# A change to a kernel

A Trainium2 kernel in Tile. Each change is traced through the code before it is run; then its result is given, and at the end why.

## The inputs

From the reference program:

~~~python
D_MODEL = 2048
BATCH = 1
SEQ = 512
DEPTH = 1
CHUNK = 64
N_MIXERS = 2
EPS = 1e-6
SSM_EXPAND = 2
D_INNER = SSM_EXPAND * D_MODEL
SSM_HEADDIM = 64
SSM_HEADS = D_INNER // SSM_HEADDIM
SSM_GROUPS = 8
SSM_HEADS_PER_GROUP = SSM_HEADS // SSM_GROUPS
SSM_STATE = 128
SSM_CONV = 4
SSD_CHUNK = CHUNK
CONV_DIM = D_INNER + 2 * SSM_GROUPS * SSM_STATE
SSM_IN = D_INNER + CONV_DIM + SSM_HEADS
DT_MIN = 1e-3
DT_MAX = 1e-1
POOL_EXPAND = 2
D_POOL = POOL_EXPAND * D_MODEL
POOL_WINDOWS = (2, 4, 8, 16)
POOL_GROUPS = len(POOL_WINDOWS)
POOL_GROUP_DIM = D_POOL // POOL_GROUPS
kernel_name = "hybrid_ssd_multiscale_pool_trunk"
_drawn_inputs = setup_inputs
def setup_inputs(seed: int = 0) -> dict:
    key = jax.random.key(seed)
    ks = jax.random.split(key, 20)
    n_a = (DEPTH + N_MIXERS - 1) // N_MIXERS
    n_b = DEPTH // N_MIXERS
    f32 = jnp.float32
    x = jax.random.normal(ks[0], (BATCH, SEQ, D_MODEL), f32)
    ln_g = 1.0 + 0.05 * jax.random.normal(ks[1], (DEPTH, D_MODEL), f32)
    final_g = 1.0 + 0.05 * jax.random.normal(ks[2], (D_MODEL,), f32)
    ssm_w_in = jax.random.normal(ks[3], (n_a, D_MODEL, SSM_IN), f32) * D_MODEL ** -0.5
    ssm_conv_w = jax.random.normal(ks[4], (n_a, SSM_CONV, CONV_DIM), f32) * SSM_CONV ** -0.5
    ssm_conv_b = 0.01 * jax.random.normal(ks[5], (n_a, CONV_DIM), f32)
    u_dt = jax.random.uniform(ks[6], (n_a, SSM_HEADS), f32)
    dt0 = jnp.exp(u_dt * (np.log(DT_MAX) - np.log(DT_MIN)) + np.log(DT_MIN))
    ssm_dt_bias = dt0 + jnp.log(-jnp.expm1(-dt0))
    ssm_a_log = jnp.log(jax.random.uniform(ks[7], (n_a, SSM_HEADS), f32, 1.0, 16.0))
    ssm_d = 1.0 + 0.1 * jax.random.normal(ks[8], (n_a, SSM_HEADS), f32)
    ssm_norm_g = 1.0 + 0.05 * jax.random.normal(ks[9], (n_a, D_INNER), f32)
    ssm_w_out = jax.random.normal(ks[10], (n_a, D_INNER, D_MODEL), f32) * D_INNER ** -0.5
    pool_w_in = jax.random.normal(ks[11], (n_b, D_MODEL, 2 * D_POOL), f32) * D_MODEL ** -0.5
    pool_w_group = jax.random.normal(ks[12], (n_b, POOL_GROUPS, POOL_GROUP_DIM, POOL_GROUP_DIM), f32) * POOL_GROUP_DIM ** -0.5
    pool_scale = 1.0 + 0.1 * jax.random.normal(ks[13], (n_b, D_POOL), f32)
    pool_w_out = jax.random.normal(ks[14], (n_b, D_POOL, D_MODEL), f32) * D_POOL ** -0.5
    return {"x": x, "ln_g": ln_g, "final_g": final_g,
            "ssm_w_in": ssm_w_in, "ssm_conv_w": ssm_conv_w, "ssm_conv_b": ssm_conv_b,
            "ssm_dt_bias": ssm_dt_bias, "ssm_a_log": ssm_a_log, "ssm_d": ssm_d,
            "ssm_norm_g": ssm_norm_g, "ssm_w_out": ssm_w_out,
            "pool_w_in": pool_w_in, "pool_w_group": pool_w_group,
            "pool_scale": pool_scale, "pool_w_out": pool_w_out}
def setup_inputs(seed=0):
    import zlib
    import numpy as np
    out = dict(_drawn_inputs(seed))
    spreads = {}
    factors = {'ssm_conv_b': 5.767}
    for name, (base, spread) in spreads.items():
        noise = np.random.default_rng([zlib.crc32(name.encode()), seed]).standard_normal(out[name].shape)
        drawn = base * np.exp(spread * noise) if base else spread * noise
        out[name] = __import__('jax').numpy.asarray(drawn.astype(out[name].dtype))
    for name, factor in factors.items():
        out[name] = (out[name] * factor).astype(out[name].dtype)
    return out
~~~

## The kernel

This version passes the check below. Lines that stand in the diff are not repeated here, as marked.

~~~python
from contextlib import ExitStack
import numpy as np
import concourse.bass as bass
import concourse.tile as tile
from concourse import mybir
from concourse._compat import with_exitstack
from concourse.masks import make_identity
F32 = mybir.dt.float32
# ... lines 9 to 15 stand in the diff
KT = DM // P
DI = 4096
G = 8
H = 64
HD = 64
NC = L // P
# ... lines 22 to 27 stand in the diff
    V, S, T, Q = nc.vector, nc.scalar, nc.tensor, nc.gpsimd
    sl = slice(None)
# ... lines 30 to 36 stand in the diff
    ps_mm = ctx.enter_context(psum("ps_mm", 2))
    ph1 = ExitStack()
# ... lines 39 to 48 stand in the diff
    V.memset(one, 1.0)
    S.activation(one, one, AF.Identity)
    par = const.tile([P, 48 * 5 + 2 * NU], F32, name="par")
    convw = par[:, 0:192].rearrange("p (t k) -> p t k", k=4)
    convb = par[:, 192:240]
    dskip = par[:, 240:240 + NU]
# ... lines 55 to 67 stand in the diff
    def rsqrt_small(dst, ssq, pool, n, width, tag, bufs=1):
        v = pool.tile([P, width], F32, name=f"{tag}_v", bufs=bufs)
        V.tensor_scalar(out=v, in0=ssq, scalar1=1.0 / n, scalar2=EPS, op0=ALU.mult, op1=ALU.add)
        r = pool.tile([P, width], F32, name=f"{tag}_r", bufs=bufs)
        S.activation(r, v, AF.Sqrt)
        V.reciprocal(r, r)
        t = pool.tile([P, width], F32, name=f"{tag}_t", bufs=bufs)
        V.tensor_tensor(out=t, in0=r, in1=r, op=ALU.mult)
        V.tensor_tensor(out=t, in0=t, in1=v, op=ALU.mult)
        V.tensor_scalar(out=t, in0=t, scalar1=-0.5, scalar2=1.5, op0=ALU.mult, op1=ALU.add)
        V.tensor_tensor(out=dst, in0=r, in1=t, op=ALU.mult)
# ... lines 79 to 117 stand in the diff
        return raw
# ... lines 119 to 137 stand in the diff
        elif k > 1:
# ... lines 139 to 155 stand in the diff
        V.tensor_tensor(out=lo[:, c, :], in0=raw[:, c, :], in1=hi[:, c, :], op=ALU.subtract)
    q0, q1 = slice(0, 4), slice(4, 8)
    for t in range(2):
        bc_raw(t, 0)
    bc_load(0, 0, q0)
    xraw[0] = load_x(0)
    bc_load(1, 0, q0)
    xraw[1] = load_x(1)
    bc_load(0, 0, q1)
    bc_load(1, 0, q1)
    xraw[2] = load_x(2)
    for k in range(KT):
        if k == 0:
            bc_split(0, 0, q0)
            split_x(0, xraw[0])
            bc_split(1, 0, q0)
        elif k % 2 == 0:
            split_x(k // 2, xraw[k // 2])
        if k % 2 == 0 and k:
            square_x(k // 2 - 1, xraw.pop(k // 2 - 1))
        if k == 2:
            for t in range(2):
                bc_split(t, 0, q1)
            xraw[3] = load_x(3)
        if k == 4:
            for t in range(2):
                bc_raw(t, 1)
                bc_load(t, 1, sl)
                if t == 0:
                    xraw[4] = load_x(4)
            xraw[5] = load_x(5)
        if k == 6:
            for t in range(2):
                bc_split(t, 1, q0)
            xraw[6] = load_x(6)
            xraw[7] = load_x(7)
        if k == 8:
            for t in range(2):
                bc_split(t, 1, q1)
        if k == 10:
            nc.sync.dma_start(par, d["par"])
            get_piece(4)
            nc.sync.dma_start(dab, d["dab"].partition_broadcast(P))
        if k == 12:
            get_piece(5)
# ... lines 201 to 212 stand in the diff
    ones = const.tile([P, P], F32, name="ones")
    Q.memset(ones, 1.0)
    Q.memset(xr[:, 0:3], 0.0)
    rtok = const.tile([P, NC], F32, name="rtok")
    rbc = const.tile([P, L], F32, name="rbc")
    def x_norm():
        pssq = ps_tr.tile([P, L], F32, name="tr")
        for c in range(NC):
            T.matmul(pssq[:, c:c + 1], sx[:, c * P:(c + 1) * P], ones[:, 0:1], start=True, stop=True)
        rsqrt_small(rtok, pssq[:, 0:NC], const, DM, NC, "rx")
        diag = sp.tile([P, NC, P], F32, name="z", bufs=2)
        for c in range(NC):
            V.tensor_scalar(out=diag[:, c, :], in0=ident, scalar1=rtok[:, c:c + 1], scalar2=None, op0=ALU.mult)
        def rest():
            prb = ps_tr.tile([P, L], F32, name="tr")
            for c in range(NC):
                T.matmul(prb[:, c * P:(c + 1) * P], ones, diag[:, c, :], start=True, stop=True)
            V.tensor_copy(out=rbc, in_=prb)
        return rest
    dt = const.tile([P, NC, H], F32, name="dt")
    cs = const.tile([P, NC, H], F32, name="cs")
    nwl = const.tile([P, NC, H], F32, name="nwl")
# ... lines 235 to 242 stand in the diff
            V.tensor_tensor(out=wa[i][:, :, H:P], in0=wd[:, c, :], in1=wa[i][:, :, 0:H], op=ALU.subtract)
        dts["w"] = wa
    def dt_mm():
# ... lines 246 to 253 stand in the diff
    def dt_softplus():
        pt = ps_tr.tile([P, NC, P], F32, name="tr")
        for c in range(NC):
            T.transpose(pt[:, c, :], dts["r"][:, c * P:(c + 1) * P], ident)
        t0 = sp.tile([P, NC, H], F32, name="z", bufs=2)
        t1 = sp.tile([P, NC, H], F32, name="y", bufs=2)
        t2 = sp.tile([P, NC, H], F32, name="z", bufs=2)
        V.tensor_tensor(out=t0, in0=pt[:, :, 0:H], in1=dtb.unsqueeze(1).to_broadcast([P, NC, H]), op=ALU.add)
        V.tensor_tensor(out=t0, in0=pt[:, :, H:P], in1=t0, op=ALU.add)
        V.scalar_tensor_tensor(out=t1, in0=t0, scalar=-1.0, in1=t0, op0=ALU.mult, op1=ALU.max)
        S.activation(t1, t1, AF.Exp, scale=-1.0)
        V.tensor_scalar(out=t2, in0=t1, scalar1=2.0, scalar2=None, op0=ALU.add)
        V.reciprocal(t2, t2)
        V.tensor_tensor(out=t1, in0=t1, in1=t2, op=ALU.mult)
        V.tensor_tensor(out=t2, in0=t1, in1=t1, op=ALU.mult)
        q = sp.tile([P, NC, H], F32, name="y", bufs=2)
        V.tensor_scalar(out=q, in0=t2, scalar1=1.0 / 17, scalar2=None, op0=ALU.mult)
        for n in (15, 13, 11, 9, 7, 5, 3):
            V.scalar_tensor_tensor(out=q, in0=q, scalar=1.0 / n, in1=t2, op0=ALU.add, op1=ALU.mult)
        V.scalar_tensor_tensor(out=q, in0=q, scalar=1.0, in1=t1, op0=ALU.add, op1=ALU.mult)
        V.tensor_scalar(out=t0, in0=t0, scalar1=0.0, scalar2=None, op0=ALU.max)
        V.scalar_tensor_tensor(out=dt, in0=q, scalar=2.0, in1=t0, op0=ALU.mult, op1=ALU.add)
        S.activation(expa, expa, AF.Exp)
        V.scalar_tensor_tensor(out=t1, in0=dt, scalar=-1.0, in1=expa.unsqueeze(1).to_broadcast([P, NC, H]),
                               op0=ALU.mult, op1=ALU.mult)
        dts["a"] = t1
    def dt_sums():
        pc = ps_tr.tile([P, NC, H], F32, name="tr")
        T.matmul(pc, tri, dts["a"], start=True, stop=True)
# ... lines 283 to 306 stand in the diff
            V.scalar_tensor_tensor(out=ca, in0=xr[:, k:k + L], scalar=convw[:, t, k:k + 1], in1=ca,
# ... lines 308 to 348 stand in the diff
            nc.sync.dma_start(ecs[hh * HD:hh * HD + HD, :], escr[2 * u + hh, :].partition_broadcast(HD))
# ... lines 350 to 474 stand in the diff
            V.scalar_tensor_tensor(out=lo[:, j, :], in0=yr[:, j, :], scalar=ng[:, kk:kk + 1],
                                   in1=h[:, j, :].bitcast(F32), op0=ALU.mult, op1=ALU.subtract)
        return h, lo
# ... lines 478 to 492 stand in the diff
    add(b0 + 3, dt_load)
    add(b0 + 10, norm_a)
    add(b0 + 16, norm_b)
    add(b0 + 16, dt_mm)
    add(b0 + 30, g_bt, 0)
    add(b0 + 26, dt_softplus)
# ... lines 499 to 505 stand in the diff
                get_piece(2 * n + k // 8 + 2)
            run(n * KT + k)
            if ps is None:
                ps = ps_mm.tile([P, L], F32, name="mm")
            mm_k(ps, pieces[2 * n + k // 8], k % 8, k)
            if k % 8 == 7:
                del pieces[2 * n + k // 8]
        if n == 2:
# ... lines 514 to 524 stand in the diff
        for k in range(n):
            (hi, lo), (yh, yl) = w[k // 2], ys[blk[k // 2]]
            hi, lo, yh, yl = hi[:, k % 2, :], lo[:, k % 2, :], yh[:, k % 2, tt], yl[:, k % 2, tt]
            T.matmul(ps, yh, hi, start=k == 0, stop=False)
            T.matmul(ps, yh, lo, start=False, stop=False)
            T.matmul(ps, yl, hi, start=False, stop=k == n - 1)
    def y_norm():
        pssq = ps_tr.tile([P, L], F32, name="tr")
        for c in range(NC):
            T.matmul(pssq[:, c:c + 1], sx[:, c * P:(c + 1) * P], ones[:, 0:1], start=True, stop=True)
        rsqrt_small(ry, pssq[:, 0:NC], const, DI, NC, "ry")
    ry = const.tile([P, NC], F32, name="ry")
    ps_o = ps_mm
    add(max(ev) + 8, y_norm)
    wlast = []
    def last_piece(i):
        raw = load_piece(wo_src(blocks[-1][i % 2], i // 2), OSH)
        hi = fp.tile(OSH, F32R, name=f"hi{i}") if i < 7 else op.tile(OSH, F32R, name="hi")
        lo = fp.tile(OSH, F32R, name=f"lo{i}") if i < 7 else op.tile(OSH, F32R, name="lo")
        S.copy(out=hi, in_=raw)
# ... lines 545 to 557 stand in the diff
                    ys[1] = load_y(1)
                if s == 2 and t % 2 == 0 and kb and len(blocks[kb + 1]) > t // 2:
                    p = blocks[kb + 1][t // 2]
                    ys[p] = load_y(p)
                for k in range(2 * nb):
                    run(step)
                    step += 1
                c = slice(s * L, (s + 1) * L)
                a = acc[t][:, c]
                if kb == 2 + t:
                    xt = fp.tile([P, L], F32, name="xt", bufs=3)
# ... lines 569 to 575 stand in the diff
                    V.tensor_tensor(out=a, in0=ps, in1=a, op=ALU.add)
# ... lines 577 to 591 stand in the diff
        xg = acc[t - 1] if t else fp.tile([P, DM], F32, name="xg")
        for s in range(4):
            ps = ps_o.tile([P, L], F32, name="mm")
            mm_o(ps, blocks[-1], wlast[2 * s:2 * s + 2], t)
            a = acc[t][:, s * L:(s + 1) * L]
            V.scalar_tensor_tensor(out=a, in0=ps, scalar=ry[:, t:t + 1], in1=a, op0=ALU.mult, op1=ALU.add)
            sq = fp.tile([P, L], F32, name="sq", bufs=2)
            S.activation(sq, a, AF.Square, accum_out=ss[:, s:s + 1])
            V.tensor_tensor(out=xg[:, s * L:(s + 1) * L], in0=a, in1=fg[:, s * L:(s + 1) * L], op=ALU.mult)
        s1 = fp.tile([P, 1], F32, name="s1", bufs=2)
        V.tensor_reduce(out=s1, in_=ss, axis=mybir.AxisListType.X, op=ALU.add)
        ro = fp.tile([P, 1], F32, name="ro", bufs=2)
        rsqrt_small(ro, s1, fp, DM, 1, "ro", 2)
        n = 2 if t < NC - 1 else 4
        for i in range(n):
            c = slice(i * (DM // n), (i + 1) * (DM // n))
            if i < n - 1:
                V.tensor_scalar(out=xg[:, c], in0=xg[:, c], scalar1=ro, scalar2=None, op0=ALU.mult)
            else:
                S.activation(xg[:, c], xg[:, c], AF.Identity, scale=ro)
            (nc.sync, nc.scalar)[i // (n - 1)].dma_start(out[t * P:(t + 1) * P, c], xg[:, c])
def layout(x, ln_g, final_g, w_in, conv_w, conv_b, dt_bias, a_log, dsk, norm_g, w_out):
    c = np.ascontiguousarray
    w = w_in[0]
    return {
        "x": c(x[0]),
        "xT": c(x[0].T.reshape(KT, P, L).transpose(1, 0, 2)),
        "lng": c(ln_g[0].reshape(KT, P).T),
        "fg": c(final_g),
        "wi": c(w[:, :10240].reshape(KT, P, 80, P).transpose(2, 1, 0, 3)),
        "wdt": c(w[:, 10240:].reshape(KT, P, H).transpose(1, 0, 2)),
        "par": c(np.concatenate([conv_w[0].reshape(4, 48, P).transpose(2, 1, 0).reshape(P, 192),
                                 conv_b[0].reshape(48, P).T, np.repeat(dsk[0], HD).reshape(NU, P).T,
                                 norm_g[0].reshape(NU, P).T], axis=1)),
        "dab": c(np.concatenate([dt_bias[0], a_log[0]])),
        "wo": c(w_out[0].reshape(G, 4, P, 4, L).transpose(0, 3, 2, 1, 4)),
    }
def kernel(x, ln_g, final_g, ssm_w_in, ssm_conv_w, ssm_conv_b, ssm_dt_bias, ssm_a_log, ssm_d,
           ssm_norm_g, ssm_w_out, **unused):
    import concourse.bacc as bacc
# ... lines 632 to 638 stand in the diff
    with tile.TileContext(nc) as tc:
        mamba_layer(tc, d, out)
    r = run_bass_kernel_spmd(nc, [{f"in_{n}": a for n, a in arrays.items()}], core_ids=[0])
    return r.results[0]["out"].reshape(1, L, DM)
~~~

## The check

Each version is built for the chip and then run in the instruction-level simulator with its race detector on. The run must end, and the outputs must be finite and agree with the reference within bounds. A version can fail by a data race, a semaphore race, a deadlock, NaN or inf, wrong values, a read of memory that it has not written, or a refusal by the build. The simulator fills memory that was never written with NaN and refuses most reads of bytes that still belong to an earlier tile. Tile gives a tile its slot at its first write; tiles of one tag take their slots in the order in which the code first writes them, while other ready work may be reordered; a deadlock over slots is found when the kernel is built. The race detector takes semaphore waits and drains, with what follows from them, as order. Queue order serves between TensorE's matmuls and transposes, except in the row-tile case below; on another engine it does not order a compute instruction's write after an earlier compute instruction's read, whatever the distance. It also counts as data races, when nothing orders them, two engines on one PSUM bank and 32-partition quadrant, reads included; two matmuls from different row tiles of one tiling mode into one bank and quadrant; and two Pool instructions in which different Q7 cores both read or both write the same 16 partitions, the cores being counted from each operand's start partition. A wait on an engine's compute instruction covers its earlier compute instructions. Most reads of SBUF or PSUM bytes last written under another tensor's name are refused, padding included.

## Change 1, to the kernel above

~~~diff
--- before.py
+++ after.py
@@ -9,7 +9,7 @@
 F32R = mybir.dt.float32r
 AF = mybir.ActivationFunctionType
 ALU = mybir.AluOpType
-MANUAL = {mybir.EngineType.PE, mybir.EngineType.SP}
+MANUAL = {mybir.EngineType.PE, mybir.EngineType.SP, mybir.EngineType.Pool}
 P = 128
 L = 512
 DM = 2048
@@ -22,6 +22,8 @@
 UPG = 4
 NU = G * UPG
 EPS = 1e-6
+KH = KT // 2
+LH = L // 2
 @with_exitstack
 def mamba_layer(ctx: ExitStack, tc: tile.TileContext, d: dict, out: bass.AP):
     nc = tc.nc
@@ -30,7 +32,6 @@
     ctx.enter_context(tc.manual_schedule(engines=MANUAL))
     const = ctx.enter_context(tc.tile_pool(name="const", bufs=1))
     wp = ctx.enter_context(tc.tile_pool(name="wp", bufs=3))
-    yp0 = ctx.enter_context(tc.tile_pool(name="yp0", bufs=1))
     dram = ctx.enter_context(tc.tile_pool(name="dram", bufs=1, space=bass.MemoryType.DRAM))
     def psum(name, bufs):
         return tc.tile_pool(name=name, bufs=bufs, space=bass.MemoryType.PSUM)
@@ -39,10 +40,10 @@
     sp = ph1.enter_context(tc.tile_pool(name="ssd", bufs=1))
     phx = ExitStack()
     xp = phx.enter_context(tc.tile_pool(name="xhat", bufs=1, side="right"))
+    ps_q = ph1.enter_context(psum("ps_q", 1))
     ps_tr = ph1.enter_context(psum("ps_tr", 2))
     ps_yd = ph1.enter_context(psum("ps_yd", 1))
     ps_yo = ph1.enter_context(psum("ps_yo", 1))
-    ps_st = ph1.enter_context(psum("ps_st", 1))
     lng = const.tile([P, KT], F32, name="lng")
     S.dma_start(lng, d["lng"])
     one = const.tile([P, 1], F32, name="one")
@@ -55,13 +56,13 @@
     ng = par[:, 240 + NU:240 + 2 * NU]
     dab = const.tile([P, 2 * H], F32, name="dab")
     dtb, expa = dab[:, 0:H], dab[:, H:2 * H]
-    def load_piece(src, shape):
-        raw = wp.tile(shape, F32, name="raw", bufs=2)
+    def load_piece(src, shape, name="ra"):
+        raw = wp.tile(shape, F32, name=name, bufs=2 if name == "ra" else 1)
         nc.sync.dma_start(raw, src)
         return raw
-    def split_piece(raw, shape, pool):
-        hi = pool.tile(shape, F32R, name="hi")
-        lo = pool.tile(shape, F32R, name="lo")
+    def split_piece(raw, shape, pool, names=("hi", "lo"), bufs=None):
+        hi = pool.tile(shape, F32R, name=names[0], bufs=bufs)
+        lo = pool.tile(shape, F32R, name=names[1], bufs=bufs)
         S.copy(out=hi, in_=raw)
         V.tensor_tensor(out=lo, in0=raw, in1=hi, op=ALU.subtract)
         return hi, lo
@@ -79,39 +80,45 @@
     yscr = [dram.tile([P, UPG, L], F32, name=f"yscr{g}") for g in range(G)]
     cscr = dram.tile([H, L], F32, name="cscr")
     escr = dram.tile([H, 2 * P], F32, name="escr")
-    seq = [("B", 0), ("C", 0)]
+    NPL = 8
+    seq = [(("B", 0), ("C", 0))]
     for u in range(NU):
         if u % UPG == 2 and u + 2 < NU:
-            seq += [("B", u // UPG + 1), ("C", u // UPG + 1)]
-        seq += [("x", u), ("z", u)]
+            seq.append((("B", u // UPG + 1), ("C", u // UPG + 1)))
+        seq.append((("x", u), ("z", u)))
+    plain = [s for pair in (seq[0], seq[1], seq[2], seq[3]) for s in pair]
+    quads = seq[NPL // 2:]
     tile_of = {"z": 0, "x": 32, "B": 64, "C": 72}
-    at = {s: i for i, s in enumerate(seq)}
+    QS = 28
+    at = {s: i * KT for i, s in enumerate(plain)}
+    for i, pair in enumerate(quads):
+        for s in pair:
+            at[s] = NPL * KT + i * QS
+    END = NPL * KT + len(quads) * QS
     WSH = [P, 8, P]
     OSH = [P, 2, L]
     blocks = [[0], [1]] + [[p, p + 1] for p in range(2, 16, 2)]
     wo_order = [(p, s) for blk in blocks[:-1] for s in range(4) for p in blk]
     def wo_src(p, s):
         return d["wo"][p // 2, s, :, p % 2 * 2:p % 2 * 2 + 2, :]
-    NP = 2 * len(seq)
     pieces = {}
-    def w_src(n):
-        kind, i = seq[n // 2]
-        return d["wi"][tile_of[kind] + i, :, (n % 2) * 8:(n % 2) * 8 + 8, :]
+    opieces = {}
+    rtag = ("ra", "ra", "rb", "rc")
+    def w_half(s, half):
+        kind, i = s
+        return d["wi"][tile_of[kind] + i, :, half * 8:half * 8 + 8, :]
     def get_piece(n):
-        if n in pieces or n >= NP + len(wo_order):
-            return
-        if n < NP:
-            pieces[n] = split_piece(load_piece(w_src(n), WSH), WSH, wp)
-        else:
-            p, s = wo_order[n - NP]
-            pieces[n] = split_piece(load_piece(wo_src(p, s), OSH), OSH, op if n % 4 == 3 else wp)
-    xh = [xp.tile([P, L], F32R, name=f"xh{k}") for k in range(KT)]
-    xl = [xp.tile([P, L], F32R, name=f"xl{k}") for k in range(KT)]
+        if n < 2 * NPL and n not in pieces:
+            pieces[n] = split_piece(load_piece(w_half(plain[n // 2], n % 2), WSH, rtag[n % 4]), WSH, wp)
+    def get_out(n, name="ra"):
+        if n < len(wo_order) and n not in opieces:
+            opieces[n] = split_piece(load_piece(wo_src(*wo_order[n]), OSH, name), OSH, op if n % 4 == 3 else wp)
+    xh = xp.tile([P, KT, L], F32R, name="xh")
+    xl = xp.tile([P, KT, L], F32R, name="xl")
+    SSH = [P, 4, LH]
     xr = sp.tile([P, L + 3], F32, name="xr")
-    xbuf = [("csb", 2), ("csb", 2), ("m", 2), ("msh", 1), ("msl", 1)]
     def load_x(k2):
-        name, bufs = xbuf[k2 % 5]
-        raw = sp.tile([P, 2, L], F32, name=name, bufs=bufs)
+        raw = xp.tile([P, 2, L], F32, name=f"s{k2}")
         n = 2 if k2 else 1
         for j in range(0, 2, n):
             nc.sync.dma_start(raw[:, j:j + n, :], d["xT"][:, 2 * k2 + j:2 * k2 + j + n, :])
@@ -119,19 +126,15 @@
     def split_x(k2, raw):
         for j in range(2):
             k = 2 * k2 + j
-            S.activation(xh[k], raw[:, j, :], AF.Identity, scale=lng[:, k:k + 1])
-            V.scalar_tensor_tensor(out=xl[k], in0=raw[:, j, :], scalar=lng[:, k:k + 1],
-                                   in1=xh[k].bitcast(F32), op0=ALU.mult, op1=ALU.subtract)
+            S.activation(xh[:, k, :], raw[:, j, :], AF.Identity, scale=lng[:, k:k + 1])
+            V.scalar_tensor_tensor(out=xl[:, k, :], in0=raw[:, j, :], scalar=lng[:, k:k + 1],
+                                   in1=xh[:, k, :].bitcast(F32), op0=ALU.mult, op1=ALU.subtract)
     sx = const.tile([P, L], F32, name="sx")
     sqs = []
-    sqbuf = [(n, 2) for n in ("xs", "bc", "y", "z", "csth", "cstl") for _ in range(2)] + \
-        [(n, 1) for n in ("bsl", "bsh")] + [("xd", 2), ("xdth", 2)]
     def square_x(k2, raw):
         for j in range(2):
-            name, bufs = sqbuf[2 * k2 + j]
-            sq = sp.tile([P, L], F32, name=name, bufs=bufs)
-            S.activation(sq, raw[:, j, :], AF.Square)
-            sqs.append(sq)
+            S.activation(raw[:, j, :], raw[:, j, :], AF.Square)
+            sqs.append(raw[:, j, :])
     def add_x(k):
         if k == 0:
             V.tensor_tensor(out=sx, in0=sqs[0], in1=sqs[1], op=ALU.add)
@@ -139,17 +142,17 @@
             V.tensor_tensor(out=sx, in0=sx, in1=sqs[k], op=ALU.add)
     def mm_k(ps, w, k8, k):
         hi, lo = w
-        T.matmul(ps, hi[:, k8, :], xh[k], start=k == 0, stop=False)
-        T.matmul(ps, hi[:, k8, :], xl[k], start=False, stop=False)
-        T.matmul(ps, lo[:, k8, :], xh[k], start=False, stop=k == KT - 1)
-    ps_bc = ps_yd.tile([P, 2, L], F32, name="yd")
+        T.matmul(ps, hi[:, k8, :], xh[:, k, :], start=k == 0, stop=False)
+        T.matmul(ps, hi[:, k8, :], xl[:, k, :], start=False, stop=False)
+        T.matmul(ps, lo[:, k8, :], xh[:, k, :], start=False, stop=k == KT - 1)
+    ps_bc = [ps_tr.tile([P, L], F32, name="tr"), ps_yd.tile([P, L], F32, name="yd")]
     w0, raws, xraw = {}, {}, {}
     def bc_raw(t, half):
-        raws[t, half] = wp.tile(WSH, F32, name="raw", bufs=2)
-        pool, a, b = (yp0, "yh", "yl") if t and half else (wp, "hi", "lo")
-        w0[t, half] = (pool.tile(WSH, F32R, name=a), pool.tile(WSH, F32R, name=b))
+        raws[t, half] = wp.tile(WSH, F32, name=rtag[2 * half + t], bufs=1 if half else 2)
+        names, bufs = (("h1h", "h1l"), 1) if t and half else (("hi", "lo"), None)
+        w0[t, half] = [wp.tile(WSH, F32R, name=n, bufs=bufs) for n in names]
     def bc_load(t, half, c):
-        nc.sync.dma_start(raws[t, half][:, c, :], w_src(2 * t + half)[:, c, :])
+        nc.sync.dma_start(raws[t, half][:, c, :], w_half(plain[t], half)[:, c, :])
     def bc_split(t, half, c):
         raw, (hi, lo) = raws[t, half], w0[t, half]
         S.copy(out=hi[:, c, :], in_=raw[:, c, :])
@@ -201,12 +204,12 @@
         if k == KT - 1:
             square_x(KT // 2 - 1, xraw.pop(KT // 2 - 1))
         for t in range(2):
-            mm_k(ps_bc[:, t, :], w0[t, k // 8], k % 8, k)
+            mm_k(ps_bc[t], w0[t, k // 8], k % 8, k)
     ident = const.tile([P, P], F32, name="ident")
     make_identity(nc, ident)
     mask = const.tile([P, 3, P], F32, name="mask")
     Q.memset(mask, 1.0)
-    for i in (0, 2):
+    for i in (0, 1):
         Q.affine_select(out=mask[:, i, :], in_=mask[:, i, :], compare_op=ALU.is_ge, fill=0.0, base=0,
                         pattern=[[1, P]], channel_multiplier=-1)
     tri = mask[:, 0, :]
@@ -235,8 +238,8 @@
     win = const.tile([P, 2, H], F32, name="win")
     dts = {}
     def dt_load():
-        wd = load_piece(d["wdt"], [P, KT, HD])
-        wa = [sp.tile([P, KT // 2, P], F32R, name=n) for n in ("msh", "msl")]
+        wd = load_piece(d["wdt"], [P, KT, HD], "rb")
+        wa = [sp.tile([P, KT // 2, P], F32R, name=n) for n in ("csb", "m")]
         for i in range(2):
             c = slice(i * 8, i * 8 + 8)
             S.copy(out=wa[i][:, :, 0:H], in_=wd[:, c, :])
@@ -246,8 +249,8 @@
         ps = ps_tr.tile([P, L], F32, name="tr")
         for k in range(KT):
             w = dts["w"][k // 8][:, k % 8, :]
-            T.matmul(ps, w, xh[k], start=k == 0, stop=False)
-            T.matmul(ps, w, xl[k], start=False, stop=k == KT - 1)
+            T.matmul(ps, w, xh[:, k, :], start=k == 0, stop=False)
+            T.matmul(ps, w, xl[:, k, :], start=False, stop=k == KT - 1)
         dr = sp.tile([P, L], F32, name="y", bufs=2)
         V.tensor_tensor(out=dr, in0=ps, in1=rbc, op=ALU.mult)
         dts["r"] = dr
@@ -283,24 +286,23 @@
         V.tensor_copy(out=cs, in_=pc)
         pl = ps_tr.tile([P, NC, H], F32, name="tr")
         T.matmul(pl, ones, dts["a"], start=True, stop=True)
-        V.tensor_tensor(out=nwl, in0=cs, in1=pl, op=ALU.subtract)
-        V.tensor_tensor(out=win[:, 0, :], in0=nwl[:, 0, :], in1=pl[:, 1, :], op=ALU.subtract)
+        V.tensor_tensor(out=nwl, in0=pl, in1=cs, op=ALU.subtract)
+        V.tensor_tensor(out=win[:, 0, :], in0=nwl[:, 0, :], in1=pl[:, 1, :], op=ALU.add)
         V.tensor_copy(out=win[:, 1, :], in_=nwl[:, 1, :])
-        S.activation(win, win, AF.Exp, scale=-1.0)
+        S.activation(win, win, AF.Exp)
     def dt_spread():
         pct = ps_tr.tile([H, NC, P], F32, name="tr")
         for c in range(NC):
             T.transpose(pct[:, c, :], cs[:, c, :], ident)
-        cst = sp.tile([H, NC, P], F32, name="xd", bufs=2)
+        cst = sp.tile([H, NC, P], F32, name="y", bufs=2)
         V.tensor_copy(out=cst, in_=pct)
         nc.sync.dma_start(cscr, cst.rearrange("h c l -> h (c l)"))
         ec = sp.tile([H, 2, P], F32, name="y", bufs=2)
         S.activation(ec[:, 0, :], cst[:, 2, :], AF.Exp)
         S.activation(ec[:, 1, :], cst[:, 3, :], AF.Exp, bias=cst[:, 2, P - 1:P])
         nc.sync.dma_start(escr, ec.rearrange("h c l -> h (c l)"))
-    def conv_silu(ps, t, name, bufs):
-        V.tensor_tensor(out=xr[:, 3:L + 3], in0=ps, in1=rbc, op=ALU.mult)
-        ca = sp.tile([P, L], F32, name=name, bufs=bufs)
+    def conv_silu(t, name):
+        ca = sp.tile([P, L], F32, name=name, bufs=2)
         V.tensor_scalar(out=ca, in0=xr[:, 3:L + 3], scalar1=convw[:, t, 3:4], scalar2=convb[:, t:t + 1],
                         op0=ALU.mult, op1=ALU.add)
         for k in range(3):
@@ -308,41 +310,41 @@
                                    op0=ALU.mult, op1=ALU.add)
         S.activation(ca, ca, AF.Silu)
         return ca
+    def normed(ps):
+        V.tensor_tensor(out=xr[:, 3:L + 3], in0=ps, in1=rbc, op=ALU.mult)
     def split(src, shape, name, bufs=1):
         hi = sp.tile(shape, F32R, name=name + "h", bufs=bufs)
         lo = sp.tile(shape, F32R, name=name + "l", bufs=bufs)
         S.copy(out=hi, in_=src)
         V.tensor_tensor(out=lo, in0=src, in1=hi, op=ALU.subtract)
         return hi, lo
-    def mm3(o, a, b, sa, sb):
-        T.matmul(o, a[0][sa], b[0][sb], start=True, stop=False)
-        T.matmul(o, a[0][sa], b[1][sb], start=False, stop=False)
-        T.matmul(o, a[1][sa], b[0][sb], start=False, stop=True)
     gr = [dict() for _ in range(G)]
     un = [dict() for _ in range(NU)]
-    def g_b(g, ps):
-        gr[g]["Bs"] = conv_silu(ps, 32 + g, "bc", 2)
-        gr[g]["B"] = split(gr[g]["Bs"], [P, L], "bs")
+    def g_b(g):
+        gr[g]["B"] = conv_silu(32 + g, "bc")
     def g_bt(g):
         pbt = ps_tr.tile([P, 2, P], F32, name="tr")
         for c in range(2):
-            T.transpose(pbt[:, c, :], gr[g]["Bs"][:, c * P:(c + 1) * P], ident)
-        gr[g]["Bt"] = split(pbt, [P, 2, P], "bt", 2)
-    def g_c(g, ps):
-        gr[g]["C"] = split(conv_silu(ps, 40 + g, "bc", 2), [P, L], "cst", 2)
+            T.transpose(pbt[:, c, :], gr[g]["B"][:, c * P:(c + 1) * P], ident)
+        Bt = sp.tile([P, 2, P], F32, name="bt", bufs=2)
+        S.copy(out=Bt, in_=pbt)
+        gr[g]["Bt"] = Bt
+    def g_c(g):
+        gr[g]["C"] = conv_silu(40 + g, "bc")
+        gr[g]["Cs"] = split(gr[g]["C"][:, LH:L], [P, LH], "cst", 2)
     def g_cb(g):
         cbm = sp.tile([P, 2, 3, P], F32, name="cbm")
+        B, C = gr[g]["B"], gr[g]["C"]
         for i in range(2):
             pcb = ps_tr.tile([P, 3, P], F32, name="tr")
             s0 = slice(i * 2 * P, i * 2 * P + P)
             s1 = slice(i * 2 * P + P, (i + 1) * 2 * P)
-            l2 = slice(i * 2 * P, (i + 1) * 2 * P)
-            mm3(pcb[:, 0:2, :], gr[g]["B"], gr[g]["C"], (sl, s0), (sl, l2))
-            mm3(pcb[:, 2, :], gr[g]["B"], gr[g]["C"], (sl, s1), (sl, s1))
+            T.matmul(pcb[:, 0::2, :], B[:, s0], C[:, i * 2 * P:(i + 1) * 2 * P], start=True, stop=True)
+            T.matmul(pcb[:, 1, :], B[:, s1], C[:, s1], start=True, stop=True)
             V.tensor_tensor(out=cbm[:, i], in0=pcb, in1=mask, op=ALU.mult)
         gr[g]["cbm"] = cbm
     def u_load(u):
-        csb = sp.tile([P, 2, L], F32, name="csb", bufs=2)
+        csb = sp.tile([P, 2, L], F32, name="csb")
         nc.sync.dma_start(csb, cscr[2 * u:2 * u + 2, :].partition_broadcast(P))
         ecs = sp.tile([P, 2 * P], F32, name="ecs", bufs=3)
         for hh in range(2):
@@ -350,125 +352,212 @@
         un[u]["csb"], un[u]["ecs"] = csb, ecs
     def u_decay(u):
         csb, h0, cbm = un[u]["csb"], 2 * u, gr[u // UPG]["cbm"]
-        m = sp.tile([P, 2, 6 * P], F32, name="m", bufs=2)
-        ma = m[:, :, 0:4 * P].rearrange("p c (h l) -> p c h l", h=2)
-        mb = m[:, :, 4 * P:6 * P].rearrange("p c (h l) -> p c h l", h=2)
+        m = sp.tile([P, 2, 6, P], F32, name="m")
         for i in range(2):
             for hh in range(2):
                 h = h0 + hh
                 la = csb[:, hh, i * 2 * P:i * 2 * P + P]
                 lb = csb[:, hh, i * 2 * P + P:(i + 1) * 2 * P]
-                for o, l, b in ((ma[:, i, hh, 0:P], la, cs[:, 2 * i, h:h + 1]),
-                                (ma[:, i, hh, P:2 * P], lb, nwl[:, 2 * i, h:h + 1]),
-                                (mb[:, i, hh, :], lb, cs[:, 2 * i + 1, h:h + 1])):
-                    if i == 0:
-                        S.activation(o, l, AF.Relu, scale=-1.0, bias=b)
-                    else:
-                        V.tensor_scalar(out=o, in0=l, scalar1=b, scalar2=0.0, op0=ALU.subtract, op1=ALU.min)
-        S.activation(m[:, 0, :], m[:, 0, :], AF.Exp, scale=-1.0)
-        S.activation(m[:, 1, :], m[:, 1, :], AF.Exp)
-        for i in range(2):
-            V.tensor_tensor(out=ma[:, i], in0=ma[:, i], op=ALU.mult,
-                            in1=cbm[:, i, 0:2, :].rearrange("p b l -> p (b l)").unsqueeze(1).to_broadcast([P, 2, 2 * P]))
-            V.tensor_tensor(out=mb[:, i], in0=mb[:, i], op=ALU.mult,
-                            in1=cbm[:, i, 2, :].unsqueeze(1).to_broadcast([P, 2, P]))
+                S.activation(m[:, i, hh, :], la, AF.Relu, scale=-1.0, bias=cs[:, 2 * i, h:h + 1])
+                S.activation(m[:, i, 2 + hh, :], lb, AF.Relu, scale=-1.0, bias=cs[:, 2 * i + 1, h:h + 1])
+                S.activation(m[:, i, 4 + hh, :], lb, AF.Exp, bias=nwl[:, 2 * i, h:h + 1])
+        S.activation(m[:, :, 0:4, :], m[:, :, 0:4, :], AF.Exp, scale=-1.0)
+        m6 = m.rearrange("p c (b h) l -> p (c b) h l", h=2)
+        V.tensor_tensor(out=m6, in0=m6, op=ALU.mult,
+                        in1=cbm.rearrange("p c b l -> p (c b) l").unsqueeze(2).to_broadcast([P, 6, 2, P]))
         un[u]["m"] = m
-    def u_x(u, ps):
-        un[u]["xs"] = conv_silu(ps, u, "xs", 2)
+    def u_x(u):
+        un[u]["xs"] = conv_silu(u, "xs")
     def u_xt(u):
         xs, h0 = un[u]["xs"], 2 * u
         pt = ps_tr.tile([P, NC, 2, HD], F32, name="tr")
         for c in range(NC):
             T.transpose(pt[:, c], xs[:, c * P:(c + 1) * P], ident)
-        xd = sp.tile([P, NC, 2, HD], F32, name="xd", bufs=2)
+        xd = sp.tile([P, NC, 2, HD], F32, name="xd")
         V.tensor_tensor(out=xd, in0=pt, in1=dt[:, :, h0:h0 + 2].unsqueeze(3).to_broadcast([P, NC, 2, HD]),
                         op=ALU.mult)
-        if u % 2 == 0:
-            un[u]["xws"] = [sp.tile([P, 2, 2, 2, HD], F32R, name=n) for n in ("xwsh", "xwsl")]
-        hi, lo = [x[:, :, u % 2] for x in un[u - u % 2]["xws"]]
         xw = sp.tile([P, 2, 2, HD], F32, name="xw")
         V.tensor_tensor(out=xw, in0=xd[:, 0:2],
                         in1=win[:, :, h0:h0 + 2].unsqueeze(3).to_broadcast([P, 2, 2, HD]), op=ALU.mult)
-        S.copy(out=hi, in_=xw)
-        V.tensor_tensor(out=lo, in0=xw, in1=hi, op=ALU.subtract)
-        un[u]["xd"] = xd
+        un[u]["xd"], un[u]["xw"] = xd, xw
     def u_state(u):
-        pst = ps_st.tile([P, 4 * HD], F32, name="st")
-        Bt, xw = gr[u // UPG]["Bt"], un[u]["xws"]
-        terms = [(Bt[0], xw[0]), (Bt[0], xw[1]), (Bt[1], xw[0])]
+        pyo = ps_yo.tile([P, 3, P], F32, name="yo")
+        Bt, xw = gr[u // UPG]["Bt"], un[u]["xw"]
         for c in range(2):
-            for i, (a, b) in enumerate(terms):
-                T.matmul(pst, a[:, c, :], b[:, c].rearrange("p u h d -> p (u h d)"), start=c + i == 0, stop=c + i == 3)
-        st = split(pst, [P, 4 * HD], "sts")
-        for i in range(2):
-            un[u + i]["sts"] = [x[:, i * 2 * HD:(i + 1) * 2 * HD] for x in st]
+            T.matmul(pyo[:, 2, :], Bt[:, c, :], xw[:, c].rearrange("p h d -> p (h d)"), start=c == 0, stop=c == 1)
+        un[u]["sts"] = split(pyo[:, 2, :], [P, P], "sts")
+        un[u]["pyo"] = pyo
     def u_yd(u):
         pyd = ps_yd.tile([P, 2, 2 * P], F32, name="yd")
         xs, x, m = un[u]["xs"], un[u]["xd"], un[u]["m"]
         for i in range(2):
             for hh in range(2):
                 r = slice(hh * HD, hh * HD + HD)
-                T.matmul(pyd[r, i, :], x[:, 2 * i, hh, :], m[:, i, hh * 2 * P:(hh + 1) * 2 * P],
+                T.matmul(pyd[r, i, :], x[:, 2 * i, hh, :], m[:, i, hh::4, :],
                          start=i == 0, stop=False, skip_group_check=True)
             for hh in range(2):
                 r = slice(hh * HD, hh * HD + HD)
-                T.matmul(pyd[r, i, P:2 * P], x[:, 2 * i + 1, hh, :], m[:, i, (4 + hh) * P:(5 + hh) * P],
+                T.matmul(pyd[r, i, P:2 * P], x[:, 2 * i + 1, hh, :], m[:, i, 2 + hh, :],
                          start=False, stop=i == 1, skip_group_check=True)
         y = sp.tile([P, L], F32, name="y", bufs=2)
         V.scalar_tensor_tensor(out=y, in0=xs, scalar=dskip[:, u:u + 1], in1=pyd.rearrange("p c l -> p (c l)"),
                                op0=ALU.mult, op1=ALU.add)
         un[u]["y"] = y
-    def u_z(u, ps):
-        z = sp.tile([P, L], F32, name="z", bufs=2)
-        V.tensor_tensor(out=z, in0=ps, in1=rbc, op=ALU.mult)
-        S.activation(z, z, AF.Silu)
-        un[u]["z"] = z
     def u_yo(u):
-        y, ecs = un[u]["y"], un[u]["ecs"]
-        pyo = ps_yo.tile([P, 2 * P], F32, name="yo")
-        mm3(pyo, un[u]["sts"], gr[u // UPG]["C"], (sl,), (sl, slice(2 * P, L)))
+        y, ecs, z = un[u]["y"], un[u]["ecs"], un[u]["z"]
+        pyo = un[u]["pyo"].rearrange("p b l -> p (b l)")[:, 0:2 * P]
+        (ah, al), (bh, bl) = un[u]["sts"], gr[u // UPG]["Cs"]
+        T.matmul(pyo, ah, bh, start=True, stop=False)
+        T.matmul(pyo, ah, bl, start=False, stop=False)
+        T.matmul(pyo, al, bh, start=False, stop=True)
         V.tensor_tensor(out=ecs, in0=pyo, in1=ecs, op=ALU.mult)
         V.tensor_tensor(out=y[:, 2 * P:L], in0=y[:, 2 * P:L], in1=ecs, op=ALU.add)
-        V.tensor_tensor(out=y, in0=y, in1=un[u]["z"], op=ALU.mult)
+        V.tensor_tensor(out=y, in0=y, in1=z, op=ALU.mult)
         nc.sync.dma_start(yscr[u // UPG][:, u % UPG, :], y)
-        sq = un[u]["z"]
         if u == 0:
             S.activation(sx, y, AF.Square)
         else:
-            S.activation(sq, y, AF.Square)
-            V.tensor_tensor(out=sx, in0=sx, in1=sq, op=ALU.add)
+            S.activation(z, y, AF.Square)
+            V.tensor_tensor(out=sx, in0=sx, in1=z, op=ALU.add)
+    lo_, hi_ = slice(0, LH), slice(LH, L)
+    form = {}
+    def x_forms(g, j):
+        k = 4 * g + 2 * j
+        n1, n2 = [(sp if n in ("csb", "m") else wp).tile([P, 2, L], F32, name=n, bufs=1)
+                  for n in (("csb", "m"), ("h1h", "h1l"))[j]]
+        for n, k0 in ((n1, k), (n2, KH + k)):
+            nc.sync.dma_start(n, d["xT"][:, k0:k0 + 2, :])
+            for i in range(2):
+                S.activation(n[:, i, :], n[:, i, :], AF.Identity, scale=lng[:, k0 + i:k0 + i + 1])
+        if j == 0:
+            for f, s in ((1, 0), (2, 4), (4, 8)):
+                form[f, g] = [xp.tile(SSH, F32R, name=f"s{s + 2 * g + i}") for i in range(2)]
+        jj = slice(2 * j, 2 * j + 2)
+        hi = {f: form[f, g][0][:, jj, :] for f in (1, 2, 4)}
+        lo = {f: form[f, g][1][:, jj, :] for f in (1, 2, 4)}
+        t = {f: lo[f].bitcast(F32) for f in lo}
+        V.tensor_tensor(out=t[1], in0=n2[:, :, hi_], in1=n1[:, :, hi_], op=ALU.subtract)
+        V.scalar_tensor_tensor(out=t[2], in0=t[1], scalar=-1.0, in1=n1[:, :, lo_], op0=ALU.mult, op1=ALU.subtract)
+        V.scalar_tensor_tensor(out=t[4], in0=t[2], scalar=-1.0, in1=n2[:, :, lo_], op0=ALU.mult, op1=ALU.subtract)
+        for f in lo:
+            S.copy(out=hi[f], in_=t[f])
+            V.tensor_tensor(out=lo[f], in0=t[f], in1=hi[f], op=ALU.subtract)
+    def x_form3(j):
+        kk = slice(2 * j, 2 * j + 2)
+        h, lo = xh[:, kk, hi_], xl[:, kk, hi_]
+        hf, lf = h.bitcast(F32), lo.bitcast(F32)
+        V.tensor_tensor(out=hf, in0=xh[:, kk, lo_], in1=h, op=ALU.subtract)
+        V.tensor_tensor(out=lf, in0=xl[:, kk, lo_], in1=lo, op=ALU.subtract)
+        V.tensor_tensor(out=lf, in0=hf, in1=lf, op=ALU.add)
+        S.copy(out=h, in_=lf)
+        V.tensor_tensor(out=lo, in0=lf, in1=h, op=ALU.subtract)
+    def q_split(n, f, own=False):
+        raw = qs[n][f]
+        qs[n, f] = split_piece(raw, WSH, wp, *((("h1h", "h1l"), 1) if own else ()))
+    def q_load(n, f, half, tile_, name):
+        qs.setdefault(n, {})[f] = load_piece(w_half(quads[n][tile_], half), WSH, name)
+    def q_add(n, f, old, half, tile_):
+        raw = qs[n][old]
+        nc.gpsimd.dma_start(raw, w_half(quads[n][tile_], half), accum_op=ALU.add)
+        qs[n][f] = raw
+    qs = {}
+    def q_events(n):
+        b = NPL * KT + n * QS
+        for o, f, a in ((-34, q_load, ("R11", 0, 0, "ra")), (-15, q_split, ("R11", True)),
+                        (-15, q_add, ("T1", "R11", 0, 1)), (-2, q_split, ("T1",)),
+                        (-2, q_add, ("T2", "T1", 1, 1)), (13, q_split, ("T2",)),
+                        (13, q_add, ("T4", "T2", 1, 0)), (24, q_split, ("T4",)),
+                        (-7, q_load, ("R12", 0, 1, "rb")), (-6, q_add, ("T3", "R12", 1, 1)),
+                        (21, q_split, ("T3",)),
+                        (-10, q_load, ("R21", 1, 0, "rc")), (1, q_split, ("R21",)),
+                        (2, q_load, ("R22", 1, 1, "rc")), (17, q_split, ("R22",))):
+            add(b + o, f, n, *a)
+    def operand(f, k):
+        if f in (1, 2, 4):
+            return [x[:, k % 4, :] for x in form[f, k // 4]]
+        k0, tt = {11: (0, lo_), 3: (0, hi_), 12: (KH, lo_), 22: (KH, hi_)}[f]
+        return [x[:, k0 + k, tt] for x in (xh, xl)]
+    def product(ps, w, f, first, step):
+        for k in range(KH):
+            if k % 2 == 0:
+                run(step + k // 2)
+            hi, lo = w()
+            ah, al = operand(f, k)
+            T.matmul(ps, hi[:, k, :], ah, start=first and k == 0, stop=False, skip_group_check=True)
+            T.matmul(ps, hi[:, k, :], al, start=False, stop=False, skip_group_check=True)
+            T.matmul(ps, lo[:, k, :], ah, start=False, stop=k == KH - 1, skip_group_check=True)
+    def pair(n, prev):
+        b = NPL * KT + n * QS
+        (kp, ip), (kq, iq) = quads[n]
+        A = ps_mm.tile([P, L], F32, name="mm")
+        s_, r_ = [x[:, (n % 2) * LH:(n % 2) * LH + LH] for x in SR]
+        sn = sp.tile([P, 2, LH], F32, name="sn")
+        zq = xr[:, 3:L + 3] if kq == "C" else sp.tile([P, L], F32, name="z", bufs=2)
+        W = lambda f: lambda: qs[n, f]
+        product(s_, W("R11"), 11, True, b)
+        S.copy(out=A[:, lo_], in_=s_)
+        if prev:
+            prev(b + 4)
+        product(r_, W("T1"), 1, True, b + 8)
+        S.copy(out=sn[:, 1, :], in_=r_)
+        product(A[:, lo_], W("R21"), 12, False, b + 12)
+        product(s_, W("T2"), 2, False, b + 16)
+        S.copy(out=sn[:, 0, :], in_=s_)
+        product(r_, W("R22"), 4, False, b + 20)
+        V.tensor_tensor(out=zq[:, lo_], in0=r_, in1=sn[:, 0, :], op=ALU.add)
+        product(s_, W("T3"), 3, False, b + 24)
+        V.tensor_tensor(out=zq[:, hi_], in0=s_, in1=sn[:, 1, :], op=ALU.add)
+        S.copy(out=A[:, hi_], in_=s_)
+        if kq == "C":
+            V.scalar_tensor_tensor(out=zq, in0=zq, scalar=-1.0, in1=rbc, op0=ALU.mult, op1=ALU.mult)
+            g_c(iq)
+        else:
+            V.tensor_tensor(out=zq, in0=zq, in1=rbc, op=ALU.mult)
+            S.activation(zq, zq, AF.Silu, scale=-1.0)
+            un[iq]["z"] = zq
+        def last(step):
+            product(A[:, hi_], W("T4"), 22, False, step)
+            normed(A)
+            (g_b if kp == "B" else u_x)(ip)
+            qs.pop(n)
+        return last
     ev = {}
     def add(step, f, *a):
         ev.setdefault(step, []).append((f, a))
     for g in range(1, G):
-        b = at["B", g] * KT
-        add(b + (27 if g > 1 else 31), g_bt, g)
-        add(b + (76 if g > 1 else 80), g_cb, g)
-    usual = [-14, 10, 31, 40, 41, 39, 44, 47]
-    ramp = [[57, 62, 54, 83, 84], [28, 56, 48, 84, 85, 73, 88, 92], [-10, 22, 33, 44, 45],
-            [-6, 14, 31, 40, 41, 39, 44, 47]]
+        b = at["B", g] + (0 if ("B", g) in plain else 20)
+        add(b + 30, g_bt, g)
+        add(b + 80, g_cb, g)
+    ramp = [[57, 62, 54, 73, 84, 90], [48, 57, 48, 66, 82, 88]]
     for u in range(NU):
-        b = at["x", u] * KT
-        w = ramp[u] if u < len(ramp) else usual
-        for o, f in zip((*w[:3], w[4]), (u_load, u_decay, u_xt, u_yd)):
-            add(b + o, f, u)
-        if u % 2:
-            add(b + w[5], u_state, u - 1)
-            add(b + w[6], u_yo, u - 1)
-            add(b + w[7], u_yo, u)
+        w = ramp[u] if u < len(ramp) else [24, 38, 50, 58, 61, 66]
+        for o, f in zip(w, (u_load, u_decay, u_xt, u_state, u_yd, u_yo)):
+            add(at["x", u] + o, f, u)
+    for n in range(len(quads)):
+        q_events(n)
+    for i in range(4):
+        add(49 + 7 * i, x_forms, i // 2, i % 2)
+        add(120 + 2 * i, x_form3, i)
     def run(step):
         for f, a in ev.pop(step, ()):
             f(*a)
     def finish(n, ps):
-        kind, i = seq[n]
-        {"B": g_b, "C": g_c, "x": u_x, "z": u_z}[kind](i, ps)
+        kind, i = plain[n]
+        if kind == "z":
+            z = sp.tile([P, L], F32, name="z", bufs=2)
+            V.tensor_tensor(out=z, in0=ps, in1=rbc, op=ALU.mult)
+            S.activation(z, z, AF.Silu)
+            un[i]["z"] = z
+        else:
+            normed(ps)
+            {"B": g_b, "C": g_c, "x": u_x}[kind](i)
     def load_y(p):
-        pool = yp0 if p % 4 == 0 else fp if p % 4 == 3 else op
-        yr = (yp0 if p == 0 else op).tile([P, 2, L], F32, name="yr", bufs=1)
+        pool = wp if p % 4 == 0 else fp if p % 4 == 3 else op
+        yr = (wp if p == 0 else op).tile([P, 2, L], F32, name="ra" if p == 0 else "yr", bufs=1 + (p == 0))
         nc.sync.dma_start(yr, yscr[p // 2][:, p % 2 * 2:p % 2 * 2 + 2, :])
         bufs = 2 if p % 4 in (1, 2) else 1
-        h = pool.tile([P, 2, L], F32R, name="yh", bufs=bufs)
-        lo = pool.tile([P, 2, L], F32R, name="yl", bufs=bufs)
+        h = pool.tile([P, 2, L], F32R, name="h1h" if p % 4 == 0 else "yh", bufs=bufs)
+        lo = pool.tile([P, 2, L], F32R, name="h1l" if p % 4 == 0 else "yl", bufs=bufs)
         for j in range(2):
             kk = 2 * p + j
             S.activation(h[:, j, :], yr[:, j, :], AF.Identity, scale=ng[:, kk:kk + 1])
@@ -478,15 +567,17 @@
     ys = {}
     def first_y():
         ys[0] = load_y(0)
-    add(len(seq) * KT - 56, first_y)
+    add(END - QS + 8, first_y)
+    add(END - 9, get_out, 0, "rc")
+    add(END - 4, get_out, 1, "rb")
     b0 = 2 * KT
     st = {}
     def norm_a():
         st["rest"] = x_norm()
     def norm_b():
         st["rest"]()
-        finish(0, ps_bc[:, 0, :])
-        finish(1, ps_bc[:, 1, :])
+        finish(0, ps_bc[0])
+        finish(1, ps_bc[1])
         finish(2, st["x0"])
     for k in range(KT):
         add(b0 + k // 2, add_x, k)
@@ -499,7 +590,7 @@
     add(b0 + 37, g_cb, 0)
     add(b0 + 53, dt_sums)
     add(b0 + 56, dt_spread)
-    for n in range(2, len(seq)):
+    for n in range(2, NPL):
         ps = None
         for k in range(KT):
             if k % 8 == 0:
@@ -514,11 +605,15 @@
             st["x0"] = ps
         else:
             finish(n, ps)
+    prev = None
+    SR = [ps_q.tile([P, L], F32, name=x) for x in ("S", "R")]
+    for n in range(len(quads)):
+        prev = pair(n, prev)
+    prev(END)
     phx.close()
-    assert NP + 3 not in pieces
     op = ctx.enter_context(tc.tile_pool(name="op", bufs=1, side="right"))
     acc = [op.tile([P, DM], F32, name=f"acc{t}") for t in range(NC)]
-    step = len(seq) * KT
+    step = END + 4
     def mm_o(ps, blk, w, t):
         tt = slice(t * P, (t + 1) * P)
         n = 2 * len(blk)
@@ -545,13 +640,13 @@
         V.tensor_tensor(out=lo, in0=raw, in1=hi, op=ALU.subtract)
         wlast.append((hi, lo))
     fp = None
-    n0 = NP
+    n0 = 0
     for kb, blk in enumerate(blocks[:-1]):
         nb = len(blk)
         for s in range(4):
             for t in range(NC):
                 if t % 2 == 0 and (nb == 2 or t == 0):
-                    get_piece(n0 + 2 + t // 2)
+                    get_out(n0 + 2 + t // 2)
                 if kb > 3 and s % 2 and t == 1 and len(wlast) < 7:
                     last_piece(len(wlast))
                 if kb == 0 and s == 0 and t == 1:
@@ -569,7 +664,7 @@
                     nc.sync.dma_start(xt, d["x"][t * P:(t + 1) * P, c])
                     V.scalar_tensor_tensor(out=a, in0=a, scalar=ry[:, t:t + 1], in1=xt, op0=ALU.mult, op1=ALU.add)
                 ps = ps_o.tile([P, L], F32, name="mm")
-                mm_o(ps, blk, [pieces[n0 + i] for i in range(nb)], t)
+                mm_o(ps, blk, [opieces[n0 + i] for i in range(nb)], t)
                 if kb == 0:
                     S.copy(out=a, in_=ps)
                 elif kb <= t + 1:
@@ -577,15 +672,15 @@
                 else:
                     V.scalar_tensor_tensor(out=a, in0=ps, scalar=ry[:, t:t + 1], in1=a, op0=ALU.mult, op1=ALU.add)
             for i in range(nb):
-                del pieces[n0 + i]
+                del opieces[n0 + i]
             n0 += nb
-        if kb == 0:
-            assert not ev
-            ph1.close()
-            ps_o = ctx.enter_context(psum("ps_o", 6))
-            fp = ctx.enter_context(tc.tile_pool(name="fp", bufs=1))
-            fg = fp.tile([P, DM], F32, name="fg")
-            nc.sync.dma_start(fg, d["fg"].partition_broadcast(P))
+            if kb == 1 and s == 1:
+                assert not ev
+                ph1.close()
+                ps_o = ctx.enter_context(psum("ps_o", 6))
+                fp = ctx.enter_context(tc.tile_pool(name="fp", bufs=1))
+                fg = fp.tile([P, DM], F32, name="fg")
+                nc.sync.dma_start(fg, d["fg"].partition_broadcast(P))
     last_piece(7)
     for t in range(NC):
         ss = fp.tile([P, 4], F32, name="ss", bufs=2)
@@ -632,7 +727,7 @@
     from concourse.bass_utils import run_bass_kernel_spmd
     arrays = layout(*[np.asarray(a) for a in (x, ln_g, final_g, ssm_w_in, ssm_conv_w, ssm_conv_b,
                                               ssm_dt_bias, ssm_a_log, ssm_d, ssm_norm_g, ssm_w_out)])
-    nc = bacc.Bacc("TRN2", target_bir_lowering=False, num_devices=1)
+    nc = bacc.Bacc("TRN2", target_bir_lowering=False, num_devices=1, dynamic_dma_scratch_size=1024)
     d = {n: nc.dram_tensor(f"in_{n}", a.shape, mybir.dt.from_np(a.dtype), kind="ExternalInput").ap()
          for n, a in arrays.items()}
     out = nc.dram_tensor("out", (L, DM), F32, kind="ExternalOutput").ap()
~~~

### Trace

1. Hunks in order.
- `MANUAL` gains Pool; `KH`, `LH` appear; pool `yp0` goes.
- PSUM: `ps_q` (tags S, R) replaces `ps_st`.
- `load_piece` and `split_piece` take names: raw tags ra (2), rb, rc; hi/lo 3 each; h1h/h1l 1 each.
- `seq` becomes pairs: 8 plain tiles of 16 steps, then quads of 28 steps.
- `xh`/`xl` become one tile each; x staging and squares move to `s0`..`s7` in `xp`; `ps_bc` splits over tr and yd.
- Mask planes are reordered; `dt_load` uses csb and m; `nwl` and `win` change sign.
- `g_*` and `u_*` are rewritten: csb, m and xd at one buffer, m as `[P,2,6,P]`, and the state in plane 2 of `pyo`.
- New: `x_forms`, `x_form3`, `q_*` (accumulating Pool DMA), `product`, `pair`, and new event offsets.
- `load_y`, `get_out` and the point where `ph1` closes move; DMA scratch is 1024.

2. PSUM banks: mm 2, S and R 2, tr 2, yd 1, yo 1, which makes 8. `yd` is now at most 2 KiB. Later, mm 2 and ps_o 6 also make 8. It fits.

3. SBUF in bytes. `xp`: 32 + 32 KiB plus twelve 4 KiB tiles, 114688. `wp`: 24 + 8 + 8 + 8 KiB, 49152. `const`: about 12320. `sp`: xr 2080, csb 4096, m 6144, y, z, bc and xs 4096 each, bt 2048, cst 4096, cbm 3072, ecs 3072, xd 2048, xw 1024, sts 1024, sn 2048, giving 47136. The sum is 223296. With 224 KiB active less 1 KiB of scratch, the bound is 228352. It fits, by about 5 KB.

4. Is the seven-product algebra right? Let weights be a, b (half 0, tiles 0, 1) and c, d (half 1), and activations p, q (half 0, lo/hi) and r, s. The forms are 1 = s-q, 2 = q-s-p, 4 = p+s-q-r, 3 = p-q. `zq` lo = (a+b)(s-q) + d(p+s-q-r) + ap + (a+b+d)(q-s-p) = -(bp+dr). `zq` hi = -(bq+ds). A lo = ap+cr. A hi = aq+cs. The negative sign is undone by `scale=-1.0` or the scalar -1.0. The values close.

5. `S.copy(out=A[:, lo_], in_=s_)` is followed by matmuls with `start=False`. The Trainium skill's PSUM page says such a seed is added to only where the bit is set. Both mm banks were covered over all 512 columns by the plain tiles (n = 2 to 7) with start at k 0, and no quad starts a group in A, so the bits stay set. In S and R the `start` comes only with R11 and T1, before the accumulations. This closes.

6. Does `x_form3` at 120 to 126 overwrite data that tile 7 still needs? It writes k 0 to 7, and tile 7 reads those in steps 112 to 119, emitted before. The staging `s0`..`s7` is last read by `add_x` at step 39, and forms start at 49. Both close.

7. Weight slots. hi/lo order per quad is T1 -2, R21 +1, T2 +13, R22 +17, T3 +21, T4 +24. Uses are at +8, +12, +16, +20, +24, +32, so each fourth allocation follows the use it needs. The `ra` load of quad n+2 stands at b+22, before the T4 split at b+24. SP waits there, but that split needs only the earlier Pool add and freed slots, so no cycle forms. The accumulating DMA and the split share one raw tile, and Tile orders them.

8. Single-buffer `xd`: unit 0 takes it at 32+54 = 86 and reads it in `u_yd` at 32+84 = 116, while unit 1 writes it at 64+48 = 112. PE has issued unit 1's transposes into one tr slot and goes on to 116 with nothing else needing tr, so `xd` frees. It stalls but moves.

9. Single-buffer `cbm`, from `cbm = sp.tile([P, 2, 3, P], F32, name="cbm")` with pool bufs 1. Readers are `u_decay` of the group's four units. The plain list is B0 C0 x0 z0 x1 z1 B1 C1, so `at["B",1]` = 96 and `add(b + 80, g_cb, 1)` is step 176. Units 2 and 3 belong to group 0 (`u // UPG`). They are quads 0 and 1 at 128 and 156, and take the usual decay offset 38 because `ramp` has two entries: steps 166 and 194. So group 1's `cbm` is first written in code at 176, before group 0's is last read at 194. For later groups the offset is +100 from the B/C quad, against the last old-group decay at 56+38 = +94, so only g = 1 is out of order.

10. Does the stall at 176 resolve, given that Vector work may be reordered? `g_cb(1)` issues matmuls on PE into two `pcb` tiles, taking both tr slots. Each is released only by `V.tensor_tensor(out=cbm[:, i], in0=pcb, ...)`, which needs the cbm slot. That slot is freed by unit 3's decay multiply, which reads `gr[0]["cbm"]`.

11. Can unit 3's decay run early? It writes `m = sp.tile([P, 2, 6, P], F32, name="m")`, also one buffer. Unit 2's `m`, written at 166, is released by `u_yd(2)` on PE at 128+61 = 189. PE is in `MANUAL`, so its order is the code's.

12. What lies on PE between 176 and 189? `u_xt(2)` at 128+50 = 178: `pt = ps_tr.tile(...)`, first written by `T.transpose`. It needs a tr slot, and both belong to the two pcb tiles. The loop is: transposes of unit 2 wait for tr; tr waits for the cbm(1) multiply; that waits for cbm(0), hence decay of unit 3; that waits for m(2), hence `u_yd(2)`; that is behind the transposes on PE. `u_yd(2)` also needs `xd` from those same transposes, so it could not go ahead anyway.

13. Could other numbers break the loop? Steps 176 and 178 both fall in quad 1's R22 product (b+20 to b+23, b = 156), where `run(step + k // 2)` visits 176, 177, 178, 179. The order is as counted. In the version before, unit 3's decay came at 160+14 = 174, ahead of 176; the new schedule moved it behind.

14. Remaining places: `max(ev) + 8` is END+46, and the close after kb 1, s 1 comes at END+52, so all events run. The forms, the masks `(0, 1)` with plane 2 off-diagonal, and `hh::4` agree with the block order in `m`.

15. Weighing: banks, bytes and algebra close. The cbm, m and tr slot cycle around steps 176 to 194 holds on every schedule that keeps PE in code order, and it would be found when the kernel is built. The forecast is a deadlock over slots.

Verdict before the run: it deadlocks (chance of passing: 7 in 100).

### Result

The version deadlocked.

~~~text
DeadlockException: Deadlock detected!
Tile cbm_1502 (needed by I-1506, InstTensorTensor from kernel.py::344) is waiting for a slot of tag 'cbm' (without tag= or offset=, a tile's tag is its name) of pool 'ssd' (bufs=1); all of that tag's slots are held by cbm_690.
Tile hi_1575 (needed by I-1577, InstTensorCopy from kernel.py::66) is waiting for a slot of tag 'hi' (without tag= or offset=, a tile's tag is its name) of pool 'wp' (bufs=3); all of that tag's slots are held by hi_1477, hi_1517, hi_1559.
Tile tr_1529 (needed by I-1530, InstMatmult from kernel.py::375) is waiting for a slot of tag 'tr' (without tag= or offset=, a tile's tag is its name) of pool 'ps_tr' (bufs=2); all of that tag's slots are held by tr_1503, tr_1507.
Tile h1h_1739 (needed by I-1741, InstTensorCopy from kernel.py::66) is waiting for a slot of tag 'h1h' (without tag= or offset=, a tile's tag is its name) of pool 'wp' (bufs=1); all of that tag's slots are held by h1h_1448.
Tile rc_1622 (needed by I-1623, InstDMACopy from kernel.py::61) is waiting for a slot of tag 'rc' (without tag= or offset=, a tile's tag is its name) of pool 'wp' (bufs=1); all of that tag's slots are held by rc_1487.
Tile m_1700 (needed by I-1701, InstActivation from kernel.py::361) is waiting for a slot of tag 'm' (without tag= or offset=, a tile's tag is its name) of pool 'ssd' (bufs=1); all of that tag's slots are held by m_1409.
If the tiles on a line above must be live at the same time, raise bufs= for their tag or give some of them another tag.
  line 734, in kernel: with tile.TileContext(nc) as tc:
~~~

## Why change 1 failed

Another version passed the same check. Against the failing version (the hunks that bear on the fault; 3 others are left out):

~~~diff
--- before.py
+++ after.py
@@ -525,9 +528,8 @@
     def add(step, f, *a):
         ev.setdefault(step, []).append((f, a))
     for g in range(1, G):
-        b = at["B", g] + (0 if ("B", g) in plain else 20)
-        add(b + 30, g_bt, g)
-        add(b + 80, g_cb, g)
+        add(at["B", g] + (30 if ("B", g) in plain else 50), g_bt, g)
+        add(at["x", 4 * g] + 24, g_cb, g)
     ramp = [[57, 62, 54, 73, 84, 90], [48, 57, 48, 66, 82, 88]]
     for u in range(NU):
         w = ramp[u] if u < len(ramp) else [24, 38, 50, 58, 61, 66]
~~~

The fault is a slot cycle on `cbm`, which has one buffer. `("B", 1)` is a plain tile at 96, so `add(b + 80, g_cb, g)` puts group 1's `g_cb` at 176. Group 0's `cbm` is last read by unit 3's `u_decay`, at 156 + 38 = 194.

The message shows the cycle. `cbm_1502`, needed by I-1506, waits for `cbm_690`. The matmuls of `g_cb(1)` hold both `tr` slots (tr_1503, tr_1507) until the multiplies with `mask`, which need the new `cbm`. Unit 2's transposes at 178 (tr_1529, I-1530) therefore wait on PE, which keeps code order. `u_yd(2)` at 189 lies behind them and frees m_1409. Unit 3's decay waits for that buffer as m_1700, so `cbm_690` is never released. The `hi`, `h1h` and `rc` waits are likely consequences.

Tile's rule decides it: a tile keeps its slot until its last use, and here PE keeps code order.

The repair's `add(at["x", 4 * g] + 24, g_cb, g)` gives 184 + 24 = 208, after 194 and before group 1's first decay at 222. That cures the order. Earlier, unit 3's decay stood at 160 + 14 = 174, before 176, and `m` had two buffers.

On a chip. The build stops while the instructions are being ordered, so no program exists and nothing reaches a chip.

The trace in hindsight. Steps 9 to 12 decided it, and the message names the same `cbm`, `tr` and `m` waits. Recounted: 176 against 194, `u_xt(2)` at 178, `u_yd(2)` at 189, and +100 against +94 for later groups. The space sum of 223296 against 228352 also holds. The passing version keeps the one-buffer `xd` of step 8, the PSUM layout, the seeded accumulation of step 5 and the seven-product scheme of step 4, so its pass settles those doubts for the simulator. No step rested on a guess or a left-out line.

To carry over. When a change moves scheduled events or cuts buffers, compute for each one-buffer tag the step of the next tile's first write and the step of the old tile's last read. Do this separately for the first groups, whose offsets differ, and follow which PSUM slots the waiting tile's producers hold.
